# A change to a kernel

A Trainium2 kernel in raw Bass. Each change is traced through the code before it is run; then its result is given, and at the end why.

## The inputs

From the reference program:

~~~python
D_MODEL = 1024
BATCH = 1
SEQ = 512
DEPTH = 1
GRID_W = 64
N_HEADS = 8
HEAD_DIM = 64
ATTN_WIDTH = N_HEADS * HEAD_DIM
CONV_WIDTH = D_MODEL // 2
CONV_K = 3
WIN_ROWS_MAX = 8
WIN_COLS = 16
Q_COL_BLOCK = 16
KEY_COL_SPAN = 32
D_FF = 4 * D_MODEL
EPS = 1e-6
NEG_INF = -1e30
PROJ_SPLITS = [ATTN_WIDTH, ATTN_WIDTH, ATTN_WIDTH, CONV_WIDTH, CONV_WIDTH, CONV_WIDTH, D_MODEL]
PROJ_WIDTH = 3 * ATTN_WIDTH + 3 * CONV_WIDTH + 2 * D_MODEL
DEPTH_2 = 2
N_A_LAYERS = DEPTH_2 // 2
N_B_LAYERS = DEPTH_2 - N_A_LAYERS
D_FF_2 = 2816
RMS_EPS = 1e-6
RWKV_HEAD = 64
RWKV_HEADS = D_MODEL // RWKV_HEAD
DECAY_LORA = 64
AAA_LORA = 64
GATE_LORA = 128
GN_EPS = 64e-5
ATT_HEAD = 64
Q_HEADS = D_MODEL // ATT_HEAD
KV_HEADS = 4
GROUP = Q_HEADS // KV_HEADS
WINDOW = 128
BLOCK = 128
KV_WIDTH = KV_HEADS * ATT_HEAD
MASK_VALUE = -1e30
_drawn_inputs = setup_inputs
def setup_inputs(seed=0):
    out = dict(first_inputs(seed))
    for name, value in second_inputs(seed + 1).items():
        if name != "x":
            out[name + "_2"] = value
    return out
def setup_inputs(seed=0):
    import zlib
    import numpy as np
    out = dict(_drawn_inputs(seed))
    spreads = {}
    factors = {'q_norm_g': 8.0,
     'k_norm_g': 8.0,
     'rwkv_w1_2': 8.0,
     'rwkv_w2_2': 8.0,
     'rwkv_gn_b_2': 3.492,
     'attn_b_q_2': 8.0}
    for name, (base, spread) in spreads.items():
        noise = np.random.default_rng([zlib.crc32(name.encode()), seed]).standard_normal(out[name].shape)
        drawn = base * np.exp(spread * noise) if base else spread * noise
        out[name] = __import__('jax').numpy.asarray(drawn.astype(out[name].dtype))
    for name, factor in factors.items():
        out[name] = (out[name] * factor).astype(out[name].dtype)
    return out
~~~

## The kernel

This version passes the check below. Parts that the changes do not touch are left out, as marked.

~~~python
from contextlib import ExitStack
import numpy as np
from concourse import mybir
from concourse.alu_op_type import AluOpType as ALU
F32 = mybir.dt.float32
F32R = mybir.dt.float32r
ACT = mybir.ActivationFunctionType
AX_X = mybir.AxisListType.X
P = 128
T = 512
D = 1024
NT = D // P
# ... lines 13 to 37 left out
VEC = {}
# ... lines 39 to 43 left out
    VEC[_name] = _v
    _v += _k
NVEC = _v
# ... lines 47 to 77 left out
def scan_restart():
    return np.broadcast_to((np.arange(T) % CH != 0).astype(np.float32), (P, T)).copy()
NA_CLASS = (0, 1, 1, 2)
NA_KEY0 = (0, 8, 24, 32)
def na_tables():
# ... lines 83 to 87 left out
    for n, j in enumerate((0, 1, 3)):
# ... lines 89 to 101 left out
def build(nc, x_in, stream, vec_in, cst_in, spread_in, restart_in, bias_in, mask_in, swa_in,
          x_out):
    ctx = ExitStack()
    with ctx:
# ... lines 106 to 109 left out
        vecs = sb("vecs", [P, NVEC])
# ... lines 111 to 113 left out
        omu = sb("omu", [P, 48])
# ... lines 115 to 125 left out
        scratch = sb("scratch", [P, 4, T])
# ... lines 127 to 134 left out
        ps = ctx.enter_context(nc.psum_tensor("ps", [P, 8, 512], F32))
        spill = nc.dram_tensor("spill", [8, P, NT, T], F32).ap()
        R_, K_, V_, LW_, A_, G_, Y_, BON_ = range(8)
        S = {n: sem(n) for n in (
# ... lines 139 to 145 stand in the diff
            "t_made", "mix_made", "mix_hi", "mix_lo", "lora_mm", "lora_tanh", "lora_hi", "lora_lo", "lora_out", "lora_g_out", "spilled", "a_spilled",
            "v_spilled", "lw_loaded", "a_loaded", "r_loaded", "k_loaded", "v_loaded", "kk_sq", "kk_sum", "kk_max", "kk_root", "kk_recip",
            "cum_made", "kkc_made", "at_made", "grown_made", "inv_made", "rkw_made", "rk_made", "prep_done",
# ... lines 149 to 156 left out
        def vec(name, k=0):
            return vecs[:, VEC[name] + k:VEC[name] + k + 1]
        def pairs(t):
            return t[:, :, 0:T].rearrange("p (a b) t -> p a b t", b=2)
        def banks(a, n=2):
            return ps[:, a:a + n, :]
# ... lines 163 to 166 left out
        rows16b = scratch[0:16, 2, :]
# ... lines 168 to 176 left out
        LORA_AT = {out: n for n, out in enumerate(LORA_OUTS)}
# ... lines 178 to 184 left out
        def u_now(k):
            return ybuf[:, k, 1:T + 1]
# ... lines 187 to 194 left out
        vb_buf = scratch[:, 2, :].rearrange("p (b k) -> p b k", b=2)
        vt_buf = scratch[:, 3, :].rearrange("p (b a k) -> p b a k", b=2, a=2)
        NORMS = ["first", "mlp"]
        for f in range(4):
            NORMS += [f"ffn{f}_post"] if f == 2 else [f"ffn{f}_pre", f"ffn{f}_post"]
            if f == 0:
                NORMS += ["mixer0_pre", "mixer0_post"]
            if f == 1:
                NORMS += ["kv"]
            if f == 2:
                NORMS += ["mixer1_pre", "mixer1_post"]
        NORM = {n: i for i, n in enumerate(NORMS)}
        PRE = [n for n in NORMS if not n.endswith("post")]
        SPLIT_NO = {n: i for i, n in enumerate(n for n in PRE if n != "mixer0_pre")}
        POST_NO = {n: i for i, n in enumerate([n for n in NORMS if n.endswith("post")])}
        PRE_AFTER = {"mixer0_post": "ffn1_pre", "ffn1_post": "kv", "ffn2_post": "mixer1_pre", "mixer1_post": "ffn3_pre"}
        SPLIT_BY_POST = set(PRE_AFTER.values())
# ... lines 212 to 224 stand in the diff
                "ffn0_pre": "norm_g0", "ffn0_post": "norm_g1", "mixer0_pre": "norm_g2", "mixer0_post": "norm_g3",
                "ffn1_pre": "norm_g4", "ffn1_post": "norm_g5", "ffn2_pre": "norm_g6", "ffn2_post": "norm_g7",
                "mixer1_pre": "norm_g8", "mixer1_post": "norm_g9", "ffn3_pre": "norm_g10", "ffn3_post": "norm_g11"}
        PAIR_STEPS = {}
        made = 0
        for cn in range(4):
            PAIR_STEPS[f"mlp{cn}"] = made
            made += 4
        for f in range(4):
            for cn, n in enumerate(FFN_CHUNKS):
                PAIR_STEPS[f"ffn{f}_{cn}"] = made
                made += n // 2
# ... lines 237 to 242 left out
        IN_LW, IN_K, IN_R = scratch[:, 0, :], scratch[:, 1, :], scratch[:, 2, :]
# ... lines 244 to 252 left out
        def in_a(m):
            return scratch[:, 3, :] if m % 2 == 0 else work[:, 21, :]
# ... lines 255 to 370 left out
        def _(sp):
            sp.dma_start(vecs[:], vec_in).then_inc(S["vecs_loaded"], 16)
# ... lines 373 to 409 left out
        def _(pool):
# ... lines 411 to 423 left out
            def lo_by_halves(n, count):
# ... lines 425 to 429 left out
                pool.drain()
                pool.sem_inc(S["lo_made"], 1)
            def rwkv_pool():
                pool.wait_ge(S["v_spilled"], 64)
                for m in range(1, NT):
# ... lines 435 to 438 left out
                    pool.drain()
# ... lines 440 to 447 left out
                    tt(rw("dg", m).rearrange("p (n t) -> p n t", t=CH), c("eye").unsqueeze(1).broadcast_to([P, NCH, 64]),
                       grown[:, :, 64:65].broadcast_to([P, NCH, 64]), ALU.mult)
# ... lines 450 to 453 left out
                    pool.drain()
# ... lines 455 to 460 left out
            def gated(m):
# ... lines 462 to 464 left out
                tt(work[:, m, :], work[:, m, :], work[:, 8 + m, :], ALU.add)
                pool.drain()
# ... lines 467 to 486 left out
            for name, n in POST_NO.items():
                end = FIRST[AFTER_POST[name]] + 1 if name in AFTER_POST else SLABS - 1
# ... lines 489 to 497 left out
                done = end
                if name not in AFTER_POST:
                    lo(end, 1)
# ... lines 501 to 509 stand in the diff
            def slab_start(first, i, s):
                pe.wait_ge(S["lo_made"], i * 2 + (first + s + 1))
                if first or not isinstance(i, int):
# ... lines 513 to 547 left out
            def eager_out(key, first, kt):
                def pair_made(k):
# ... lines 550 to 552 left out
                    elif k % 2 == 0:
                        pe.wait_ge(banks_free[1], (first - kt) // 2 + k // 2 + 1)
                eager_slab(first, hid_hi, hid_lo, kt, pair_made)
            def pre_slabs(name, first, count, hi=act_hi, lo=act_lo):
                eager_slab(first, hi, lo, NT, lambda k: pe.wait_ge(S["ulo_made"], NT * SPLIT_NO[name] + k + 1))
                if name == "first":
                    pe.wait_ge(S["consts_loaded"], 16)
                slab(first, 0, 1, hi, lo, early=lambda: sums(name), middle=lambda: spread_rms(name))
                if count > 2:
                    slabs(first, count, hi, lo, begin=1)
            def post_slabs(name, first, hi, lo, kt=8, eager=None, begin=0):
                for i in range(begin, 2):
                    for s in range(2):
                        if eager is not None and i + s == 0:
# ... lines 567 to 573 stand in the diff
                sum_of(name, 7, False, True).then_inc(S["sum_mm"], 1)
                spread_rms(name)
                stay_warm(4, bank=1 if name in AFTER_POST else 3)
            def stay_warm(n, bank):
                for _ in range(n):
                    mm(ps[:, bank, :], c("ones"), cst[:, 0:512], start=True, stop=True)
            def wide_slab(first, s, hi, lo, k0):
                slab_start(first, 0, s)
                for m in range(4):
                    for k in range(4):
                        a = k * 512 + m * 128
                        wh, wl = w_hi[:, s, a:a + 128], w_lo[:, s, a:a + 128]
                        out = ps[:, 4 * s + m, :]
                        mm(out, wh, hi[:, k0 + k, :], start=(k == 0), stop=False)
                        mm(out, wh, lo[:, k0 + k, :], start=False, stop=False)
# ... lines 589 to 595 stand in the diff
                for t in range(4):
                    inst = mm(ps[:, 4, t:t + 1], squares(name)[:, k, 128 * t:128 * t + 128], c("mean", n=1),
                              start=(start and t == 0), stop=stop, skip_group_check=True)
                return inst
            def spread_rms(name):
                pe.wait_ge(S["rstd_made"], NORM[name] + 1)
                spread_column().then_inc(S["rstd_mm"], 1)
            def spread_column():
                for t in range(4):
                    inst = mm(ps[:, 5, 128 * t:128 * t + 128], small[:, 8 + t:9 + t].broadcast_to([P, 128]), c("ident"), start=True, stop=True)
                return inst
            def ffn(f):
                for cn, kt in enumerate(FFN_CHUNKS):
# ... lines 609 to 611 left out
                    else:
                        if cn == 0:
                            eager_slab(first, act_hi, act_lo, NT, lambda k: pe.wait_ge(S["ulo2_made"], k + 1))
# ... lines 615 to 621 left out
            def attention(a, q_of, k_of, v_of):
                g0, steps = 16 * a, STEPS[a]
                for t in range(steps + 4):
                    if a == 1 and t == 3:
                        pe.wait_ge(banks_free[1], FIRST["o2"] // 2)
                    if t < steps:
                        if t >= 2:
                            pe.wait_ge(S["at_added"], g0 + t - 1)
                        elif a == 1:
                            pe.wait_ge(S["at_sink"], t + 1)
                        for h in range(2):
                            out = ps[:, SCORE_BANKS[t % 2] + h, :]
                            for part, keys in enumerate(k_of(t, h)):
# ... lines 635 to 637 left out
                        if t < 4:
                            stay_warm(1, bank=5 if a else 4)
# ... lines 640 to 744 left out
            def out_products(s, k, begin=False, end=False):
                pe.wait_ge(S["gn_lo"], SPLITS.index(k) + 1)
# ... lines 747 to 749 left out
            def output_step(kind, k):
                pe.wait_ge(S["gn_lo"], SPLITS.index(k) + 1)
# ... lines 752 to 757 left out
            def rwkv_pe(begin, end):
                seen = {}
                def made(name, count):
# ... lines 761 to 823 left out
            def qk_sums():
                for n, pair in enumerate((0, 2, 1, 3)):
# ... lines 826 to 862 left out
            for cn in range(4):
                if cn == 0:
                    pre_slabs("mlp", FIRST["mlp_in0"], 4)
                else:
# ... lines 867 to 875 stand in the diff
            slab(FIRST["r"], 0, 1, act_hi, act_lo)
            slabs(FIRST["r"], 4, act_hi, act_lo, begin=1)
            n = FIRST["lora"]
            pe.wait_ge(S["lo_made"], n + 1)
            pe.wait_ge(banks_free[0], n // 2)
            for kind, col in enumerate((0, 0, 128)):
# ... lines 882 to 898 left out
            for at, (kind, m) in enumerate(LORA_OUTS):
# ... lines 900 to 921 left out
            stay_warm(6, bank=7)
# ... lines 923 to 953 left out
        def _(act):
            af = nc.scalar.activation
            def hi_next(first, i, s):
# ... lines 957 to 959 left out
                nc.scalar.copy(w_hi[:, 1 - s, :], w_raw[:, 1 - s, :]).then_inc(S["hi_made"], 1)
# ... lines 961 to 986 left out
            def square_of_x(name, n):
                af(square_pair(name, n), pairs(x)[:, n], ACT.Square).then_inc(S["sq_made"], 1)
            def root(name):
                halved = name.startswith("ffn") and name.endswith("post")
                act.wait_ge(S["sum_mm"], NORM[name] + 1)
# ... lines 992 to 997 stand in the diff
            def pre(name, free, x_ready):
                act.wait_ge(S["slab_mm"], free)
                for k in range(NT):
                    x_ready(k)
                    dst = hid_hi if name == "kv" else act_hi
                    af(dst[:, k, :], x[:, k, :], ACT.Copy, scale=vec(GAIN[name], k)).then_inc(S["uhi_made"], 1)
                    if k % 2:
                        square_of_x(name, k // 2)
            def second_hi():
                for k in range(NT):
# ... lines 1008 to 1017 stand in the diff
            def hid_half(key, i, s, pair=None):
                act.wait_ge(S["prod_made"], i + (PAIR_STEPS[key] + 1) if pair is None else i * 2 + (PAIR_STEPS[key] + s + 1))
                nc.scalar.copy(pairs(hid_hi)[:, i if pair is None else pair], banks(2 * s)).then_inc(S["hid_hi_made"], 1)
            def post_slabs(name, first, head=None, second=True):
                for n in range(3):
# ... lines 1023 to 1027 left out
                    af(square_pair(name, n), pairs(ybuf)[:, n], ACT.Square).then_inc(S["sq_made"], 1)
# ... lines 1029 to 1032 left out
                af(squares(name)[:, 6, :], ybuf[:, 6, 0:T], ACT.Square).then_inc(S["half_sq"], 1)
                n = first + 5
                if name in WEIGHTS_EARLY:
                    act.wait_ge(raw_loaded[1], (n // 2 + 1) * 16)
                    act.wait_ge(S["slab_mm"], n - 1)
                    nc.scalar.copy(w_hi[:, 1, 0:1024], w_raw[:, 1, 0:1024]).then_inc(S["hi_half"], 1)
                act.wait_ge(banks_free[1], first // 2 + 2)
                af(squares(name)[:, 7, :], ybuf[:, 7, 0:T], ACT.Square).then_inc(S["sq_made"], 1)
                if name in WEIGHTS_EARLY:
                    nc.scalar.copy(w_hi[:, 1, 1024:2048], w_raw[:, 1, 1024:2048]).then_inc(S["hi_made"], 1)
                root(name)
            def ffn(f, free=None, x_ready=None):
                if f != 2:
                    pre(f"ffn{f}_pre", free, x_ready)
                for cn, n in enumerate(FFN_CHUNKS):
                    first = FIRST[f"ffn{f}_in{cn}"]
                    key = f"ffn{f}_{cn}"
                    def silu(i):
                        act.wait_ge(S["gate_scaled"], i + (GATE_STEPS[key] + 1))
                        af(banks(0), banks(0), ACT.Silu).then_inc(S["gate_made"], 1)
# ... lines 1053 to 1069 left out
            def attention(a):
                g0, steps = 16 * a, STEPS[a]
                for t in range(steps + 3):
                    if a == 0 and 3 <= t <= steps + 2:
# ... lines 1074 to 1077 left out
                        nc.scalar.copy(vt_buf[:, u % 2, :, :], ps[:, 5, 0:256].rearrange("p (a k) -> p a k", a=2)).then_inc(S["at_vtok"], 1)
                    if 3 <= t <= steps + 2:
# ... lines 1080 to 1083 left out
                        nc.scalar.copy(pt_buf[:, u % 2, :, :, :],
# ... lines 1085 to 1089 left out
                        for h in range(2):
                            p = p_buf[:, t % 4, h, 0:KEYS[a]]
                            inst = af(p, p, ACT.Exp, bias=tiny(NEG_MAX, t)[:, h:h + 1], accum_out=tiny(SUM, t)[:, h:h + 1])
                        inst.then_inc(S["at_exp"], 1)
# ... lines 1094 to 1101 stand in the diff
                if k:
                    act.wait_ge(S["mix_made"], NT * j + k)
                    nc.scalar.copy(MIX_TO[j][0][:, k - 1, :], mix_bank(NT * j + k - 1)).then_inc(S["mix_hi"], 1)
            def rwkv_act():
                norm_of_x("mixer0_pre", x_after("ffn0_post"))
                r0, n0, k0 = FIRST["r"], FIRST["lora"], FIRST["k"]
                def keep(n, tiles, pair):
                    act.wait_ge(S["slab_mm"], n + 1)
                    nc.scalar.copy(pairs(tiles)[:, pair], banks(2 * (n % 2))).then_inc(banks_free[n % 2], 1)
                hi_next(r0, 0, 0)
                for k in range(NT + 1):
                    mix(0, k)
                hi_next(r0, 0, 1)
                keep(r0, work, 0)
                for k in range(NT + 1):
# ... lines 1117 to 1134 left out
                nc.scalar.copy(lora_hidden(0), ps[0:64, 0, :]).then_inc(S["lora_hi"], 1)
                nc.scalar.copy(lora_hidden(1), ps[64:128, 1, :]).then_inc(S["lora_hi"], 1)
# ... lines 1137 to 1139 left out
                nc.scalar.copy(lora_hidden(2), ps[:, 2, :]).then_inc(S["lora_hi"], 1)
                act.wait_ge(S["spilled"], 16)
                for k in range(NT + 1):
                    for kind in range(2) if k < NT else ():
                        act.wait_ge(S["lora_mm"], 3 + LORA_AT[kind, k])
                        af(work[:, 8 * kind + k, :], lora_bank(kind, k), ACT.Sigmoid, bias=vec(("w0", "a0")[kind], k)).then_inc(S["lora_out"], 1)
# ... lines 1146 to 1170 left out
                for n in range(4):
                    i, s = divmod(n, 2)
                    hi_next(FIRST["v"], i, s)
                    if n == 0:
                        for m in range(NT):
                            af(work[:, m, :], work[:, 8 + m, :], ACT.Square, scale=vec("k_k", m)).then_inc(S["kk_sq"], 1)
# ... lines 1177 to 1191 left out
                    nc.scalar.copy(pairs(v_tiles)[:, n], banks(2 * s)).then_inc(banks_free[s], 1)
                    act.wait_ge(banks_free[s], FIRST["v"] // 2 + i + 1)
                    act.dma_start(pairs(spill[V_])[:, n], pairs(v_tiles)[:, n]).then_inc(S["v_spilled"], 16)
# ... lines 1195 to 1197 left out
            def keys(m):
# ... lines 1199 to 1201 left out
                af(kkc, IN_K, ACT.Copy, scale=vec("k_k", m)).then_inc(S["kkc_made"], 1)
                act.wait_ge(S["a_loaded"], 16 * (m + 1))
                af(rw("K", m), in_a(m), ACT.Identity, scale=vec("k_a", m), bias=oma[:, m:m + 1]).then_inc(S["at_made"], 1)
# ... lines 1205 to 1209 left out
            def rwkv_act_jobs():
                for kind, m in ORDER:
                    if kind == "LY0":
                        act.wait_ge(S["job_mm"], JOB[kind, m])
                        af(rk_sums, c("blk1"), ACT.Copy, scale=vec("r_k", m)).then_inc(S["rkw_made"], 1)
# ... lines 1215 to 1230 left out
                    if kind == ("gq" if m < NT - 1 else "scale"):
                        act.wait_ge(S["dve_jobs"], OUT["bonus", m][1])
                        af(work[:, 8 + m, :], work[:, 8 + m, :], ACT.Identity, bias=vec("gn_b", m)).then_inc(S["gn_affine"], 1)
                    if kind == "split":
                        act.wait_ge(S["gn_gated"], m + 1)
                        act.wait_ge(S["dve_jobs"], OUT["Q", NT - 2][1])
                        nc.scalar.copy(hid_hi[:, m, :], work[:, m, :]).then_inc(S["gn_hi"], 1)
# ... lines 1238 to 1255 left out
            act.wait_ge(S["spare_set"], 1)
            act.wait_ge(S["vecs_loaded"], 16)
            act.wait_ge(raw_loaded[0], 16)
            nc.scalar.copy(w_hi[:, 0, :], w_raw[:, 0, :]).then_inc(S["hi_made"], 1)
            for k in range(NT):
                if k % 4 == 0:
                    act.wait_ge(S["x2_loaded"] if k else S["x_loaded"], 16)
                af(act_hi[:, k, :], x[:, k, :], ACT.Copy, scale=vec(GAIN["first"], k)).then_inc(S["uhi_made"], 1)
# ... lines 1264 to 1269 left out
            def square_qk(i, s):
                for n in (s, 2 + s):
                    act.wait_ge(banks_free[s], 4 + n // 2)
                    af(pairs(area)[:, 8 + n // 2 * 4 + s], pairs(work)[:, n], ACT.Square).then_inc(S["qk_sq"], 1)
# ... lines 1274 to 1282 left out
            def branch(i, s, dst):
                nc.scalar.copy(dst[:, 4 * s:4 * s + 4], ps[:, 4 * s:4 * s + 4, :]).then_inc(banks_free[s], 1)
            slabs(FIRST["conv_branch"], 2, lambda i, s: branch(i, s, work))
            slabs(FIRST["attn_branch"], 2, lambda i, s: branch(i, s, ybuf[:, :, 0:T]))
            def gates(i, s):
                act.wait_ge(banks_free[s], i + (FIRST["gates"] // 2 + 1))
                af(scratch[:, 0:2, :], scratch[:, 0:2, :], ACT.Sigmoid).then_inc(S["sig_made"], 1)
            def gates_and_hi(i, s):
                gates(i + 2, s)
                act.wait_ge(S["tile_made"], i * 2 + (s + 1))
                nc.scalar.copy(pairs(hid_hi)[:, i * 2 + s], pairs(ybuf)[:, i * 2 + s]).then_inc(S["merged_hi"], 1)
# ... lines 1294 to 1321 left out
            nc.scalar.copy(work[:, 16:18, :], ps[:, 4:6, :]).then_inc(S["vtok_out"], 1)
            attention(1)
            for k in range(NT):
                act.wait_ge(S["at_osb"], STEPS[0] + STEPS[1])
                nc.scalar.copy(act_hi[:, k, :], work[:, k, :]).then_inc(S["merged_hi"], 1)
            post_slabs("mixer1_post", FIRST["o2"])
            ffn(3, FIRST["ffn3_in0"], x_after("mixer1_post"))
            for k in (1, 3, 4):
                act.wait_ge(S["x_made"], T_BEFORE["ffn3_post"] + k + 1)
                first = k // 2 * 2
                act.dma_start(x_out[:, first:k + 1], x[:, first:k + 1, :]).then_inc(S["out_stored"], 16)
            for k in (5, 7):
                act.wait_ge(S["x_end"], k - 4)
# ... lines 1335 to 1338 left out
        def _(dve):
            tt = nc.vector.tensor_tensor
            stt = nc.vector.scalar_tensor_tensor
            ts = nc.vector.tensor_scalar
            copy = nc.vector.tensor_copy
            def add_squares(name, n):
                dve.drain()
                dve.wait_ge(S["sq_made"], 4 * NORM[name] + n + 1)
                to = banks(6) if n < 3 else pairs(squares(name))[:, 0]
                return tt(to, banks(6), square_pair(name, n), ALU.add)
            def norm(name, added=False, beside=lambda part: None):
                r = NORM[name]
                if not added:
                    for n in range(1, 4):
                        inst = add_squares(name, n)
                    inst.then_inc(S["sq_added"], 1)
                beside(0)
                dve.wait_ge(S["root_made"], r + 1)
                nc.vector.reciprocal(small[:, 8:12], small[:, 4:8]).then_inc(S["rstd_made"], 1)
                beside(1)
                dve.wait_ge(S["rstd_mm"], r + 1)
            def lo_of_x(name, k):
                dve.wait_ge(S["uhi_made"], NT * SPLIT_NO[name] + k + 1)
                hi, lo = (hid_hi, hid_lo) if name == "kv" else (act_hi, act_lo)
                stt(out=lo[:, k, :], in0=x[:, k, :], scalar=vec(GAIN[name], k), in1=hi[:, k, :].bitcast(F32),
                    op0=ALU.mult, op1=ALU.subtract).then_inc(S["ulo_made"], 1)
            def pre(name):
# ... lines 1366 to 1368 left out
                def second_lo(part):
                    for k in range(4 * part, 4 * part + 4):
                        dve.wait_ge(S["uhi2_made"], k + 1)
                        stt(out=act_lo[:, k, :], in0=x[:, k, :], scalar=vec(GAIN["ffn2_pre"], k), in1=act_hi[:, k, :].bitcast(F32),
                            op0=ALU.mult, op1=ALU.subtract).then_inc(S["ulo2_made"], 1)
                if name == "kv":
                    norm(name, beside=second_lo)
                else:
                    norm(name)
                keep_rms()
            def keep_rms():
                copy(scratch[:, 3, :], ps[:, 5, :])
                dve.drain()
            def post_slabs(name, first, body):
                for n in range(3):
                    dve.wait_ge(S["slab_mm"], first + n + 1)
                    body(slice(2 * n, 2 * n + 2), banks(2 * (n % 2))).then_inc(banks_free[n % 2], 1)
# ... lines 1386 to 1388 left out
                body(slice(6, 7), banks(2, 1)).then_inc(S["half_out"], 1)
                sq = squares(name)
                dve.wait_ge(S["sq_made"], 4 * NORM[name] + 3)
                dve.drain()
                tt(sq[:, 1, :], ps[:, 7, :], sq[:, 5, :], ALU.add)
                tt(ps[:, 6, :], ps[:, 6, :], sq[:, 4, :], ALU.add)
                dve.drain()
                dve.wait_ge(S["half_sq"], POST_NO[name] + 1)
                tt(sq[:, 0, :], ps[:, 6, :], sq[:, 6, :], ALU.add).then_inc(S["sq_added"], 1)
                dve.wait_ge(S["slab_mm"], first + 4)
                body(slice(7, 8), banks(3, 1)).then_inc(banks_free[1], 1)
            def post(name):
                norm(name, added=True)
                for k in range(NT + 3):
                    if k >= 5 and k < NT and name not in AFTER_POST:
                        stt(out=ps[:, k - 5, :], in0=ybuf[:, k, 0:T], scalar=vec(GAIN[name], k), in1=ps[:, 5, :],
# ... lines 1405 to 1411 stand in the diff
                        tt(x[:, k, :], beside, x[:, k, :], ALU.add).then_inc(S["x_beside"], 1)
                    elif k < NT:
                        stt(out=work[:, k, :], in0=ybuf[:, k, 0:T], scalar=vec(GAIN[name], k), in1=ps[:, 5, :],
                            op0=ALU.mult, op1=ALU.mult).then_inc(S["t_scaled"], 1)
                    if k >= 3 and name in PRE_AFTER:
                        lo_of_x(PRE_AFTER[name], k - 3)
            rms2 = scratch[:, 3, :].unsqueeze(1).broadcast_to([P, 2, T])
# ... lines 1419 to 1423 left out
            def scaled(dst, s):
                return tt(dst, banks(2 * s), rms2, ALU.mult)
            def add_to(acc):
                def body(i, s):
                    a = pairs(acc)[:, i * 2 + s]
                    tt(a, banks(2 * s), a, ALU.add).then_inc(banks_free[s], 1)
                return body
            def ffn(f):
                if f != 2:
                    pre(f"ffn{f}_pre")
                for cn, n in enumerate(FFN_CHUNKS):
                    first, key = FIRST[f"ffn{f}_in{cn}"], f"ffn{f}_{cn}"
                    with dve.Fori(0, n // 2) as i:
                        dve.drain()
                        dve.wait_ge(S["slab_mm"], i * 2 + (first + 1))
                        scaled(banks(0), 0).then_inc(S["gate_scaled"], 1)
                        dve.wait_ge(S["gate_made"], i + (GATE_STEPS[key] + 1))
                        scaled(work[:, 8:10, :], 0).then_inc(banks_free[0], 1)
                        dve.drain()
                        dve.wait_ge(S["slab_mm"], i * 2 + (first + 2))
                        tt(banks(2), banks(2), work[:, 8:10, :], ALU.mult).then_inc(S["prod_made"], 1)
                        dve.wait_ge(S["hid_hi_made"], i + (PAIR_STEPS[key] + 1))
                        tt(pairs(hid_lo)[:, i], banks(2), pairs(hid_hi)[:, i].bitcast(F32), ALU.subtract).then_inc(banks_free[1], 1)
                    first += n
                    if cn == 0:
                        slabs(first, 4, lambda i, s: copy(pairs(ybuf)[:, i * 2 + s], banks(2 * s)).then_inc(banks_free[s], 1))
                    elif cn == 1:
                        slabs(first, 4, add_to(ybuf))
                    else:
                        post_slabs(f"ffn{f}_post", first, lambda at, p: tt(ybuf[:, at, 0:T], p, ybuf[:, at, 0:T], ALU.add))
                post(f"ffn{f}_post")
            def attention(a, heads_bias):
                g0, steps = 16 * a, STEPS[a]
                def sinks_of(t):
                    b = SCORE_BANKS[t % 2]
                    return copy(ps[:, b:b + 2, 256:257], sinks[:, 2 * (t // 4):2 * (t // 4) + 2].unsqueeze(2))
# ... lines 1460 to 1462 left out
                for t in range(steps + 4):
                    if t < steps:
# ... lines 1465 to 1467 left out
                        for h in range(2):
                            inst = nc.vector.tensor_tensor_reduce(p_buf[:, t % 4, h, 0:KEYS[a]], ps[:, SCORE_BANKS[t % 2] + h, 0:KEYS[a]],
                                                                  heads_bias(t)[:, h, :], 1.0, 2 * MASKED, ALU.add, ALU.max,
                                                                  tiny(MAX, t)[:, h:h + 1])
                        if a == 1 and t + 2 < steps and (t + 2) % 4 < 2:
                            dve.drain()
                            inst = sinks_of(t + 2)
                        inst.then_inc(S["at_added"], 1)
                        dve.drain()
                        if t >= 2:
                            dve.wait_ge(S["at_exp"], g0 + t - 1)
                        ts(tiny(NEG_MAX, t), tiny(MAX, t), -1.0, None, ALU.mult).then_inc(S["at_max"], 1)
# ... lines 1480 to 1485 left out
                    if t >= 4:
                        u = t - 4
                        tile, j = divmod(u, 4)
                        dve.wait_ge(S["at_o"], g0 + u + 1)
# ... lines 1490 to 1507 stand in the diff
                    for k in range(NT + 1):
                        e = NT * j + k
                        if k < NT:
# ... lines 1511 to 1518 stand in the diff
                            tt(lo[:, k - 1, :], mix_bank(e - 1), hi[:, k - 1, :].bitcast(F32), ALU.subtract).then_inc(S["mix_lo"], 1)
                        if j == 4 and k:
                            m = k - 1
                            if m < NT - 1:
# ... lines 1523 to 1525 left out
                            copy(area[:, 8 + m, :], lora_bank(2, m)).then_inc(S["lora_g_out"] if m < NT - 1 else banks_free[1], 1)
# ... lines 1527 to 1536 left out
                ts(rows16, ps[0:16, 7, :], 1e-24, None, ALU.max).then_inc(S["kk_max"], 1)
# ... lines 1538 to 1541 left out
                post_slabs("mixer0_post", FIRST["rwkv_o"], lambda at, p: copy(ybuf[:, at, 0:T], p))
# ... lines 1543 to 1545 left out
            def mask(name):
                return c(name).unsqueeze(1).broadcast_to([P, NCH, 64])
            def mask4(name):
                return c(name).unsqueeze(1).unsqueeze(1).broadcast_to([P, 2, 2, 64])
            def scan(m):
# ... lines 1551 to 1553 left out
                nc.vector.tensor_tensor_scan(cum, restart, IN_LW, 0.0, ALU.mult, ALU.add).then_inc(S["cum_made"], 1)
            def products_0():
# ... lines 1556 to 1559 left out
                dve.drain()
# ... lines 1561 to 1565 left out
                tt(chunks(rw("dg", 0)), mask("eye"), grown[:, :, 64:65].broadcast_to([P, NCH, 64]), ALU.mult)
                dve.wait_ge(S["job_mm"], JOB["spread", 0])
                tt(kkc, kkc, ps[:, BANK["spread", 0], :], ALU.mult).then_inc(S["dve_jobs"], 1)
                dve.drain()
                tt(b, kkc, in_a(0), ALU.mult)
                tt(chunks(rw("KK", 0)), chunks(kkc), grown[:, :, 0:64], ALU.mult)
                dve.drain()
                tt(b, b, cum, ALU.mult).then_inc(S["prep_done"], 1)
            def rwkv_dve_jobs():
                dve.wait_ge(S["v_spilled"], 64)
                for kind, m in ORDER[1:]:
# ... lines 1577 to 1596 left out
                    if kind == "split":
                        dve.wait_ge(S["gn_hi"], SPLITS.index(m) + 1)
# ... lines 1599 to 1601 left out
                    if kind == "gs":
                        if m:
                            dve.wait_ge(S["gn_root"], m)
                        ts(gn_var, ps[:, 7, 128:136], GN_EPS, None, ALU.add).then_inc(S["dve_jobs"], 1)
# ... lines 1606 to 1615 left out
                    if kind in RESULTS:
                        for part in results_of(kind):
# ... lines 1618 to 1623 left out
                            if part == "KabT1":
                                dve.drain()
# ... lines 1626 to 1631 left out
                    if kind == "gx":
                        w = work[:, m, :]
                        if m == NT - 1:
                            dve.drain()
                            inst = tt(w, w, p, ALU.mult)
                            dve.drain()
                            tt(w, w, work[:, 8 + m, :], ALU.add).then_inc(S["gn_gated"], 1)
# ... lines 1639 to 1642 left out
                    elif kind == "X":
                        tt(chunks(rw("X", m)), chunks(p), mask("first"), ALU.mult)
                        dve.drain()
# ... lines 1646 to 1669 left out
            nc.vector.memset(spare[:, 0:2], 1.0).then_inc(S["spare_set"], 1)
# ... lines 1671 to 1676 left out
            for s in range(2):
                dve.wait_ge(S["slab_mm"], 1 + s)
                scaled(pairs(ybuf)[:, s], s).then_inc(banks_free[s], 1)
# ... lines 1680 to 1684 left out
            for s in range(2):
                dve.wait_ge(S["slab_mm"], 5 + s)
                z = ybuf[:, 4 + 2 * s:6 + 2 * s, 1:T + 1]
                scaled(scratch[:, 0:2, :], s).then_inc(banks_free[s], 1)
                dve.drain()
                tt(z, scratch[:, 0:2, :], z, ALU.mult)
                dve.drain()
            def conv(j):
                z = ybuf[:, 4 + j, :]
                ts(area[:, 16 + j, :], z[:, 0:T], vec("conv_w", j), None, ALU.mult)
                dve.drain()
                for n in (1, 2):
                    stt(out=area[:, 16 + j, :], in0=z[:, n:n + T], scalar=vec("conv_w", 4 * n + j), in1=area[:, 16 + j, :],
                        op0=ALU.mult, op1=ALU.add)
                    dve.drain()
            def qk_pair(n):
                dve.wait_ge(S["slab_mm"], 7 + n)
                scaled(pairs(work)[:, n], n % 2).then_inc(banks_free[n % 2], 1)
# ... lines 1703 to 1708 left out
            dve.drain()
            copy(hid_hi[:, 4:8, :], area[:, 16:20, :])
            dve.drain()
# ... lines 1712 to 1715 left out
            def v_pair(s):
                dve.wait_ge(S["slab_mm"], 11 + s)
                scaled(pairs(work)[:, 4 + s], s).then_inc(banks_free[s], 1)
            dve.wait_ge(S["qk_sum"], 1)
            dve.drain()
            ts(rows16, ps[0:16, 4, :], 1 / 64, EPS, ALU.mult, ALU.add).then_inc(S["qk_mean"], 1)
# ... lines 1722 to 1724 left out
            for j in range(8):
# ... lines 1726 to 1728 left out
                if j < 4:
# ... lines 1730 to 1732 left out
                    dve.drain()
# ... lines 1734 to 1746 left out
            dve.drain()
# ... lines 1748 to 1755 left out
            for n, acc in enumerate((ybuf, work)):
                with dve.Fori(0, 2) as i:
                    for s in range(2):
                        dve.drain()
                        dve.wait_ge(S["slab_mm"], i * 2 + (n0 + 4 * n + s + 1))
                        scaled(scratch[:, 0:2, :], s).then_inc(banks_free[s], 1)
# ... lines 1762 to 1764 left out
                        if n == 1:
                            dve.drain()
                            tt(y, y, a, ALU.add).then_inc(S["tile_made"], 1)
                            dve.wait_ge(S["merged_hi"], i * 2 + (s + 1))
                            tt(pairs(hid_lo)[:, i * 2 + s], y, pairs(hid_hi)[:, i * 2 + s].bitcast(F32), ALU.subtract).then_inc(S["merged_made"], 1)
            slabs(FIRST["w_o"], 4, add_to(x))
            pre("mlp")
            for cn in range(4):
                def relu2(i, s):
                    stt(out=work[:, 8:10, :], in0=banks(2 * s), scalar=0.0, in1=rms2, op0=ALU.max, op1=ALU.mult)
                    dve.drain()
                    tt(banks(2 * s), banks(2 * s), work[:, 8:10, :], ALU.mult)
                    dve.drain()
                    scaled(banks(2 * s), s).then_inc(S["prod_made"], 1)
# ... lines 1779 to 1781 left out
                    dve.drain()
# ... lines 1783 to 1788 left out
            def biased(dst, b, s):
                scaled(dst, s)
                dve.drain()
                return tt(dst, dst, b.unsqueeze(2).broadcast_to([P, 2, T]), ALU.add)
            for s in range(2):
                dve.wait_ge(S["slab_mm"], FIRST["kv"] + s + 1)
                at = VEC["b_kv"] + 2 * s
                biased(work[:, 20 + 2 * s:22 + 2 * s, :], vecs[:, at:at + 2], s).then_inc(banks_free[s], 1)
            ffn(2)
            pre("mixer1_pre")
            with dve.Fori(0, 2) as i:
                for s in range(2):
# ... lines 1801 to 1803 left out
                    dve.drain()
                    b = b_q8[:].rearrange("p (a b) -> p a b", b=2)[:, i * 2 + s]
                    tt(q, q, b.unsqueeze(2).broadcast_to([P, 2, T]), ALU.add).then_inc(banks_free[s], 1)
# ... lines 1807 to 1887 left out
~~~

## The check

Each version is built for the chip and then run in the instruction-level simulator with its race detector on. The run must end, and the outputs must be finite and agree with the reference within bounds. A version can fail by a data race, a semaphore race, a deadlock, NaN or inf, wrong values, a read of memory that it has not written, or a refusal by the build. The simulator fills memory that was never written with NaN and refuses most reads of bytes that still belong to an earlier tile.

## Change 1, to the kernel above

~~~diff
--- before.py
+++ after.py
@@ -139,7 +139,7 @@
             "vecs_loaded", "consts_loaded", "x_loaded", "x2_loaded", "bias_loaded", "spread_loaded", "swa_loaded", "out_stored",
             "raw0_loaded", "raw1_loaded", "hi_made", "lo_made", "slab_mm", "banks0_free", "banks1_free",
             "half_mm", "half_out", "half_sq", "hi_half", "sq_made", "sq_added", "sum_mm", "root_made", "rstd_made", "rstd_mm", "grstd_mm",
-            "u_made", "uhi_made", "ulo_made", "uhi2_made", "ulo2_made", "t_scaled", "x_made", "x_end", "x_beside", "spare_set",
+            "u_made", "rms_kept", "u_beside", "uhi_made", "ulo_made", "uhi2_made", "ulo2_made", "t_scaled", "x_made", "x_end", "x_beside", "spare_set",
             "gate_scaled", "gate_made", "prod_made", "hid_hi_made", "sig_made", "tile_made", "merged_hi", "merged_made", "branch_made", "conv_done",
             "qk_sq", "qk_sum", "qk_mean", "qk_root", "qk_recip", "qk_bcast", "qk_done",
             "at_s", "at_added", "at_max", "at_exp", "at_recip", "at_p", "at_pt", "at_ptsb", "at_vblk", "at_vt", "at_vtok", "at_o", "at_osb", "at_sink", "vtok_mm", "vtok_out",
@@ -212,13 +212,15 @@
         def squares(name):
             return work[:, 0:8, :] if name == "first" else work[:, 12:20, :]
         def square_pair(name, n):
-            return pairs(squares(name))[:, n] if n else banks(6)
+            return pairs(squares(name))[:, n] if n or name == "mixer0_pre" else banks(6)
         WEIGHTS_EARLY = {n: i for i, n in enumerate(PRE_AFTER)}
+        HALVED = ("ffn0_post",) + tuple(PRE_AFTER)
+        ADDED_NO = {n: i for i, n in enumerate(n for n in NORMS if n != "mixer0_pre")}
         T_BEFORE = {}
         made = 0
         for n in POST_NO:
             T_BEFORE[n] = made
-            made += NT // 2 if n in PRE_AFTER else NT
+            made += NT // 2 if n in HALVED else NT
         AFTER_POST = {"ffn0_post": "r", "mixer0_post": "ffn1_in0", "ffn1_post": "kv", "ffn2_post": "q2",
                       "mixer1_post": "ffn3_in0"}
         GAIN = {"first": "norm1_g", "mlp": "norm2_g", "kv": "kv_norm_g",
@@ -501,9 +503,13 @@
                 if name in WEIGHTS_EARLY:
                     lo_by_halves(end, WEIGHTS_EARLY[name] + 1)
                     done = end + 1
-                for k in range(0, NT, 2) if name in PRE_AFTER else range(NT if name in AFTER_POST else 5):
-                    pool.wait_ge(S["t_scaled"], T_BEFORE[name] + (k // 2 if name in PRE_AFTER else k) + 1)
+                for k in range(0, NT, 2) if name in HALVED else range(5):
+                    pool.wait_ge(S["t_scaled"], T_BEFORE[name] + (k // 2 if name in HALVED else k) + 1)
                     tt(x[:, k, :], x[:, k, :], work[:, k, :], ALU.add).then_inc(S["x_made"], 1)
+                if name == "ffn0_post":
+                    pool.wait_ge(S["rms_kept"], 1)
+                    for k in range(2, NT):
+                        tt(u_now(k), x[:, k, :], scratch[:, 3, :], ALU.mult).then_inc(S["u_beside"], 1)
         @block.tensor
         def _(pe):
             mm = nc.tensor.matmul
@@ -567,7 +573,7 @@
                             eager()
                         else:
                             slab(first, i, s, hi, lo, kt=kt, half=S["half_mm"] if i + s == 2 else None)
-                pe.wait_ge(S["sq_added"], NORM[name] + 1)
+                pe.wait_ge(S["sq_added"], ADDED_NO[name] + 1)
                 sum_of(name, 0, True, False)
                 sum_of(name, 1, False, False)
                 pe.wait_ge(S["sq_made"], 4 * NORM[name] + 4)
@@ -589,7 +595,7 @@
                         inst = mm(out, wl, hi[:, k0 + k, :], start=False, stop=(k == 3))
                 inst.then_inc(S["slab_mm"], 1)
             def sums(name):
-                pe.wait_ge(S["sq_added"], NORM[name] + 1)
+                pe.wait_ge(S["sq_added"], ADDED_NO[name] + 1)
                 sum_of(name, 0, True, False)
                 sum_of(name, 1, False, True).then_inc(S["sum_mm"], 1)
             def sum_of(name, k, start, stop):
@@ -867,9 +873,13 @@
                     slabs(FIRST[f"mlp_in{cn}"], 4, act_hi, act_lo)
                 out_slabs(f"mlp{cn}", FIRST[f"mlp_out{cn}"], 8)
             ffn(0)
-            sums("mixer0_pre")
+            for n in range(4):
+                pe.wait_ge(S["sq_made"], 4 * NORM["mixer0_pre"] + n + 1)
+                sum_of("mixer0_pre", 2 * n, n == 0, False)
+                inst = sum_of("mixer0_pre", 2 * n + 1, False, n == 3)
+            inst.then_inc(S["sum_mm"], 1)
             spread_rms("mixer0_pre")
-            stay_warm(4, bank=2)
+            stay_warm(2, bank=2)
             def mixed(j):
                 return lambda k: pe.wait_ge(S["mix_lo"], NT * j + k + 1)
             eager_slab(FIRST["r"], act_hi, act_lo, NT, mixed(0))
@@ -992,6 +1002,7 @@
                 af(small[:, 4:8], ps[:, 4, 0:4], ACT.Sqrt, bias=eps[:, halved:halved + 1], scale=4.0 if halved else 1.0).then_inc(S["root_made"], 1)
             def norm_of_x(name, x_ready):
                 for n in range(4):
+                    x_ready(2 * n)
                     x_ready(2 * n + 1)
                     square_of_x(name, n)
                 root(name)
@@ -1008,10 +1019,10 @@
                     af(act_hi[:, k, :], x[:, k, :], ACT.Copy, scale=vec(GAIN["ffn2_pre"], k)).then_inc(S["uhi2_made"], 1)
             def x_after(name):
                 def ready(k):
-                    if name in PRE_AFTER and k % 2:
-                        act.wait_ge(S["x_beside"], NT // 2 * WEIGHTS_EARLY[name] + k // 2 + 1)
+                    if k % 2:
+                        act.wait_ge(S["x_beside"], NT // 2 * HALVED.index(name) + k // 2 + 1)
                     else:
-                        act.wait_ge(S["x_made"], T_BEFORE[name] + (k // 2 if name in PRE_AFTER else k) + 1)
+                        act.wait_ge(S["x_made"], T_BEFORE[name] + k // 2 + 1)
                 return ready
             def x_after_slabs(first):
                 return lambda k: act.wait_ge(banks_free[k // 2 % 2], first // 2 + k // 4 + 1)
@@ -1094,8 +1105,10 @@
             def mix(j, k):
                 if k < NT:
                     e = NT * j + k
-                    if j == 0:
+                    if j == 0 and k < 2:
                         act.wait_ge(S["u_made"], k + 1)
+                    elif j == 0:
+                        act.wait_ge(S["u_beside"], k - 1)
                     if e >= 3:
                         act.wait_ge(S["mix_lo"], e - 2)
                     af(mix_bank(e), u_now(k), ACT.Copy, scale=omu[:, NT * MIX[j] + k:NT * MIX[j] + k + 1]).then_inc(S["t_made"], 1)
@@ -1405,7 +1418,7 @@
                             op0=ALU.mult, op1=ALU.mult)
                         dve.drain()
                         tt(x[:, k, :], ps[:, k - 5, :], x[:, k, :], ALU.add).then_inc(S["x_end"], 1)
-                    elif k < NT and k % 2 and name in PRE_AFTER:
+                    elif k < NT and k % 2 and name in HALVED:
                         beside = ps[:, 2 + k // 2 % 2, :]
                         stt(out=beside, in0=ybuf[:, k, 0:T], scalar=vec(GAIN[name], k), in1=ps[:, 5, :], op0=ALU.mult, op1=ALU.mult)
                         dve.drain()
@@ -1490,18 +1503,25 @@
                         copy(work[:, tile, 128 * j:128 * j + 128], ps[:, 3, 0:128]).then_inc(S["at_osb"], 1)
             def rwkv_dve():
                 dve.drain()
-                ts(omu[:], vecs[:, VEC["mu0"]:VEC["mu0"] + 48], -1.0, 1.0, ALU.mult, ALU.add)
+                mus = vecs[:, VEC["mu0"]:VEC["mu0"] + 48]
+                ts(omu[:], mus, -1.0, 1.0, ALU.mult, ALU.add)
                 ts(oma[:], vecs[:, VEC["k_a"]:VEC["k_a"] + 8], -1.0, 1.0, ALU.mult, ALU.add)
-                norm("mixer0_pre")
+                dve.drain()
+                gains = vecs[:, VEC["norm_g2"]:VEC["norm_g2"] + 8].unsqueeze(1).broadcast_to([P, 6, 8])
+                for to in (omu[:], mus):
+                    to = to.rearrange("p (j k) -> p j k", k=8)
+                    tt(to, to, gains, ALU.mult)
+                dve.drain()
+                norm("mixer0_pre", added=True)
                 nc.vector.memset(ybuf[:, :, 0:1], 0.0)
                 def u_of(k):
-                    stt(out=u_now(k), in0=x[:, k, :], scalar=vec(GAIN["mixer0_pre"], k), in1=ps[:, 5, :],
-                        op0=ALU.mult, op1=ALU.mult).then_inc(S["u_made"], 1)
+                    tt(u_now(k), x[:, k, :], ps[:, 5, :], ALU.mult).then_inc(S["u_made"], 1)
                 def hidden_lo(kind):
                     a, b = LORA_ROWS[kind]
                     dve.wait_ge(S["lora_hi"], kind + 1)
                     tt(lora_hidden(kind, 1), ps[a:b, kind, :], lora_hidden(kind).bitcast(F32), ALU.subtract).then_inc(S["lora_lo"], 1)
                 u_of(0)
+                copy(scratch[:, 3, :], ps[:, 5, :]).then_inc(S["rms_kept"], 1)
                 u_of(1)
                 for j in range(6):
                     hi, lo = MIX_TO[j]
@@ -1511,8 +1531,6 @@
                             dve.wait_ge(S["t_made"], e + 1)
                             stt(out=mix_bank(e), in0=ybuf[:, k, 0:T], scalar=vec(f"mu{MIX[j]}", k), in1=mix_bank(e),
                                 op0=ALU.mult, op1=ALU.add).then_inc(S["mix_made"], 1)
-                        if j == 0 and k + 2 < NT:
-                            u_of(k + 2)
                         if k:
                             dve.wait_ge(S["mix_hi"], e)
                             dve.wait_ge(S["mix_made"], e)
~~~

### Trace

1. The hunks, in order.
 - Semaphores `rms_kept` and `u_beside` are new.
 - `square_pair("mixer0_pre", 0)` moves from PSUM banks 6-7 to `work[:, 12:14]`. `HALVED` and `ADDED_NO` are new, and `T_BEFORE` follows `HALVED`.
 - Pool: even-tile adds for `ffn0_post`, then `u_now(2..7)` from `x` and `scratch[:, 3]`.
 - PE: both `sq_added` waits use `ADDED_NO`. `mixer0_pre` sums eight tiles into bank 4, with two warmers in bank 2.
 - ACT: `x_ready(2 * n)` is added, `x_after` is recounted, and `mix(0, k)` waits `u_beside` from k = 2.
 - DVE: odd tiles of `ffn0_post` go through banks 2/3. Gains are folded into `omu` and `mus`. `norm(..., added=True)` is used, `rms` is copied to `scratch[:, 3]`, and `u_of(k + 2)` is removed.

2. Counts for the posts. `HALVED` is ffn0, mixer0, ffn1, ffn2, mixer1, the order of `POST_NO` without `ffn3_post`. `T_BEFORE` becomes 0, 4, 8, 12, 16, 20. For `ffn0_post`, DVE takes k = 0, 2, 4, 6 through `t_scaled` and k = 1, 3, 5, 7 through `x_beside`. Pool waits `t_scaled` 1..4 and increments `x_made` 1..4. For `ffn3_post`, DVE gives five `t_scaled` (k = 0..4) and Pool runs `range(5)`, so it waits 21..25. The closing ACT waits `T_BEFORE["ffn3_post"] + k + 1` for k = 1, 3, 4 are 22, 24, 25, and all are reached.

3. `x_beside`: ffn0 gives 1..4 and mixer0 5..8. ACT waits `NT // 2 * HALVED.index(name) + k // 2 + 1`, which for mixer0 with k = 7 is 8. Does the old `WEIGHTS_EARLY` index survive in these waits? No, the replaced line was its use there. `WEIGHTS_EARLY` still numbers four posts for the half-weight counts, none of which changed.

4. `sq_added`: `norm("mixer0_pre", added=True)` skips the add, so one increment vanishes. `ADDED_NO` gives first 0, mlp 1, ffn0_pre 2, ffn0_post 3, mixer0_post 4. For `mixer0_post` PE waits 5, and DVE supplies its fifth increment in that `post_slabs`. Both printed waiters are changed.

5. Is every square of `mixer0_pre` ready for PE? `NORM["mixer0_pre"]` is 4, after four norms of four `sq_made` each. ACT increments 17..20 and PE waits 17, 18, 19, 20. Pair n covers tiles 2n and 2n+1, which `sum_of` reads as k = 2n and 2n+1. Tile 0 now lies in `work[:, 12]`, written by ACT before count 17.
   WAR on `work[:, 12:20]`: the last readers are PE's `ffn0_post` sums. ACT's first new square waits `x_made` 1, which follows DVE's scaled tile, `rstd_mm`, `root_made` and `sum_mm`. Closed by `act.wait_ge(S["sum_mm"], NORM[name] + 1)`.

6. Accumulation in bank 4. `start=(start and t == 0)` is true only for n = 0, k = 0, t = 0. The Trainium skill's PSUM page says the first flag clears the written bits of the whole bank in the quadrants written, so columns 1..3 overwrite at k = 0 and add from k = 1. The last call stops and its final instruction increments `sum_mm`. ACT's earlier read of bank 4 precedes `root_made`, on which the previous `rstd_made` depends; PE waited for that in `spread_rms`. No collision.

7. Banks 2 and 3 during `ffn0_post`. DVE writes bank 2 at k = 1, bank 3 at k = 3, 2 at 5, 3 at 7. A drain sits between each `stt` and its `tt`, and k = 3's drain lies between the k = 1 read and the k = 5 write. PE's output slabs there were already read by `body` before `norm`. PE meanwhile warms bank 1, as `ffn0_post` is in `AFTER_POST`, then writes bank 4. `stay_warm(2, bank=2)` comes after `rstd_made` for `mixer0_pre`, which DVE issues after `dve.drain()` at the head of `rwkv_dve`. Closed.

8. Can PE, ACT and DVE block one another? ACT squares need `x_made` and `x_beside`, both from the `ffn0_post` phase. PE then sums, ACT roots, DVE inverts, PE spreads, DVE writes u(0), copies and increments `rms_kept`, and Pool proceeds. Pool holds the low half of slab r+1 back until its six products, while slab r's low half falls under `end = FIRST[AFTER_POST[name]] + 1`. The body of `hi_next` is partly left out, so its exact waits are not judged. PE's slab r needs `mix_lo`, which needs u, which Pool makes without a PE slab. No printed cycle.

9. Pool's operands. It reads `x[:, k, :]` for k = 2..7. Odd tiles come from DVE, whose opening drain precedes the `rms_kept` increment. Even tiles come from Pool itself with no drain between write and read. Does the warning on consecutive Pool instructions bite? Each lane reads its own partitions, and `rms_kept` follows ACT's squares, which waited for all four `x_made` through `x_ready(2 * n)`. That closes completion too. `scratch[:, 3]` is written by the copy carrying the increment. All operands are SBUF, legal for Pool.

10. Writes to `ybuf`. Pool writes columns 1..512 of tiles 2..7; the memset touches column 0. DVE's old reads of `ybuf` precede the drain, and ACT's old squares precede the `ffn0_post` sum. New readers: ACT for k = 2 waits `u_beside` 1, for k = 4 waits 3, for k = 7 waits 6. DVE's shifted read of tile k waits `t_made`, after ACT's wait. Tiles 0 and 1 wait `u_made` 1 and 2. Later j values follow on the same engine. Omitted waits on `u_made` cannot be checked; the printed one never asks above 2.

11. `scratch[:, 3]`: earlier DVE reads as `rms2` are before drains. Pool's last read is at `u_beside` 6, which all of mix 0 requires, so any buffer reuse behind the mixes comes later. The loads into `in_a` follow the spill, later still. DVE's copy reads bank 5 while ACT writes `mix_bank(0)`. That definition is left out, but formerly `u_of(1)` through `u_of(7)` read bank 5 at the same points and beyond, so the exposure only shrinks.

12. Arithmetic. Mix is `(1 - mu) * g * x * r + mu * g * shifted(x * r)`. `omu` is computed from the original `mus`, then a drain, then both are multiplied by `norm_g2`, which is `GAIN["mixer0_pre"]`. In `(j k)` with k = 8, column 8j+k receives gain k, matching `omu[:, NT * MIX[j] + k]` and `vec(f"mu...", k)`. Each is multiplied once. The drain afterwards and `u_made` order ACT's read of `omu`; `mus` is read by DVE. Shapes `[P, 6, 8]` agree. The shifted zero column stays zero.

13. Weighing: no fault is found on a printed line. The riskiest access is Pool's `u_now(k)` from `x` and the kept rms, beside ACT and DVE readers; it is closed by `pool.wait_ge(S["rms_kept"], 1)` and `act.wait_ge(S["u_beside"], k - 1)`. Residual risk is in unseen users of `u_made`, `sq_added` and `mix_bank`. The forecast is a pass.

Verdict before the run: it passes the check (chance of passing: 86 in 100).

### Result

The version passed the check. It also gave the right result on a Trainium2 chip.

## Why change 1 passed

A near version failed with a data race:

~~~text
PsumBankConflict: PSUM bank conflict (core 0): Activation READ(ps) and the earlier DVE READ(ps) both use PSUM bank 5, partitions 0-31, and nothing orders them: the earlier instruction is DVE instruction #401 and engine Activation is only synchronized with DVE instructions through #398.
Prior Instruction I-18218 : DVE TensorTensor out=[dt.float32@ybuf_set+515:[[4112, 128], [1, 512]]] in=[dt.float32@x_res_set+512:[[4096, 128], [1, 512]], dt.float32@ps_set+2560:[[4096, 128], [1, 512]]] op=AluOpType.mult  update:S[u_made]++1
[cut]
~~~

From that version to this one:

~~~diff
--- before.py
+++ after.py
@@ -1122,6 +1122,4 @@
                     act.wait_ge(S["slab_mm"], n + 1)
                     nc.scalar.copy(pairs(tiles)[:, pair], banks(2 * (n % 2))).then_inc(banks_free[n % 2], 1)
-                act.wait_ge(S["rstd_mm"], NORM["mixer0_pre"] + 1)
-                nc.scalar.copy(scratch[:, 3, :], ps[:, 5, :]).then_inc(S["rms_kept"], 1)
                 hi_next(r0, 0, 0)
                 for k in range(NT + 1):
@@ -1524,4 +1522,5 @@
                     tt(lora_hidden(kind, 1), ps[a:b, kind, :], lora_hidden(kind).bitcast(F32), ALU.subtract).then_inc(S["lora_lo"], 1)
                 u_of(0)
+                copy(scratch[:, 3, :], ps[:, 5, :]).then_inc(S["rms_kept"], 1)
                 u_of(1)
                 for j in range(6):
~~~

The rule, from the message and the Trainium skill's PSUM page, is that two engines may not access one bank and quadrant together, reads included. The easiest break is the copy of the mixer norm's rms out of bank 5, because DVE's `u_of(0)` and `u_of(1)` read that bank at the same moment.

In this version the copy, `copy(scratch[:, 3, :], ps[:, 5, :]).then_inc(S["rms_kept"], 1)`, sits on DVE between them. All three reads are on DVE's single in-order queue, so no second engine reads the rms from the bank. Pool starts its six products only after `pool.wait_ge(S["rms_kept"], 1)` and reads `scratch[:, 3, :]` in SBUF.

The near version placed the copy on ACT behind `act.wait_ge(S["rstd_mm"], NORM["mixer0_pre"] + 1)`. That wait orders the copy after PE's spread, but not against DVE's reads, which begin at the same semaphore. The message gives DVE #401 with output offset 515, tile 1 of `ybuf`, and `ps` offset 2560, bank 5, so it is `u_of(1)`. ACT was synchronized with DVE only through #398. The message does not print the ACT instruction. It is likely the removed copy, the only ACT read of bank 5 in the differing lines.

The trace in hindsight. The forecast was right. The recounts hold: `T_BEFORE` 0 to 20 in fours, `mixer0_post` at `sq_added` 5, `sq_made` 17 to 20, `u_beside` 1, 3 and 6.

Step 9 gave the order of the copy and Pool. Step 11 came nearest the real risk, bank 5 shared by DVE and ACT, but closed it by comparing with the former `u_of` reads while `mix_bank` is left out. It never said that the engine of the copy decides the case, and step 13 ranked Pool's products as riskiest instead. Step 8 rested partly on the left-out body of `hi_next`. The pass settles the doubts about `mix_bank`, `u_made` and `sq_added` for this version.

To carry over. When a change adds a read of a PSUM bank that another engine is already reading, check that the two reads are ordered or on the same engine; a wait on the bank's producer does not order two readers.
